# A change to a kernel

A Trainium2 kernel in raw Bass. Each change is traced through the code before it is run; then its result is given, and at the end why.

## The inputs

From the reference program:

~~~python
D_MODEL = 1024
BATCH = 1
SEQ = 1024
DEPTH = 2
DEC_BATCH = 8
DEC_SEQ = 1
PAST_LEN = 2048
PAGE_SIZE = 128
N_EVEN = (DEPTH + 1) // 2
N_ODD = DEPTH // 2
H_A = 4
DK_A = D_MODEL // 8
DV_A = D_MODEL // 8
CONV_A = 4
CHUNK_A = 64
H_B = 8
DH_B = D_MODEL // 16
Q_BLOCK = 128
FORGET_BIAS = 9.0
D_CONV = D_MODEL
CONV_C = 31
N_MEM = 256
H_X = 4
DH_X = D_MODEL // H_X
D_FF = 4 * D_MODEL
EPS = 1e-6
W_QK_A = H_A * DK_A
W_V_A = H_A * DV_A
W_B = H_B * DH_B
W_CONV_A = 2 * W_QK_A + W_V_A
OFF_ZA = W_CONV_A
OFF_AA = OFF_ZA + W_V_A
OFF_BA = OFF_AA + H_A
OFF_QB = OFF_BA + H_A
OFF_KB = OFF_QB + W_B
OFF_VB = OFF_KB + W_B
OFF_FB = OFF_VB + W_B
P_EVEN = OFF_FB + H_B
kernel_name = 'hybrid_gdn_fox_conformer_step'
F32 = jnp.float32
~~~

The reference program's inputs, by name, type and shape:

~~~text
x_prompt: float32 [1, 1024, 1024]
x_sample: float32 [8, 1, 1024]
mem_prompt: float32 [1, 256, 1024]
cache_fox_k: float32 [1, 160, 128, 8, 64]
cache_fox_v: float32 [1, 160, 128, 8, 64]
cache_fox_logf: float32 [1, 160, 128, 8]
page_table: int32 [8, 16]
state_gdn: float32 [1, 8, 4, 128, 128]
state_gdn_conv: float32 [1, 8, 3, 1536]
state_cfm_conv: float32 [1, 8, 30, 1024]
cache_mem_k: float32 [2, 8, 256, 4, 256]
cache_mem_v: float32 [2, 8, 256, 4, 256]
norm_mix: float32 [2, 1024]
w_in_e: float32 [1, 1024, 3600]
conv_a: float32 [1, 4, 1536]
a_log: float32 [1, 4]
dt_bias: float32 [1, 4]
gnorm_a: float32 [1, 128]
b_f: float32 [1, 8]
w_out_e: float32 [1, 1024, 1024]
w_pw1: float32 [1, 1024, 2048]
b_pw1: float32 [1, 2048]
w_dw: float32 [1, 31, 1024]
b_dw: float32 [1, 1024]
ln_g: float32 [1, 1024]
ln_b: float32 [1, 1024]
w_pw2: float32 [1, 1024, 1024]
norm_mem: float32 [2, 1024]
norm_x: float32 [2, 1024]
w_xq: float32 [2, 1024, 1024]
w_xkv: float32 [2, 1024, 2048]
w_xo: float32 [2, 1024, 1024]
norm_f: float32 [2, 1024]
w_up: float32 [2, 1024, 4096]
w_down: float32 [2, 4096, 1024]
norm_out: float32 [1024]
~~~

## The kernel

This version passes the check below. Parts that the changes do not touch are left out, as marked.

~~~python
from contextlib import ExitStack, contextmanager
import concourse.bass as bass
from concourse import mybir
P = 128
D = 1024
KC = D // P
SEQ, NB = 1024, 8
T = SEQ + NB
N3 = T // 3
QT = SEQ // P
PAST, PAGE = 2048, 128
NPG = PAST // PAGE
HA, HB, DHB = 4, 8, 64
HX, DHX, NMEM = 4, 256, 256
# ... lines 15 to 22 left out
AX = mybir.AxisListType
ds = bass.ds
# ... lines 25 to 46 left out
class Steps:
    def __init__(self, eng, sem):
        self.eng, self.sem, self.n, self.at = eng, sem, 0, None
    def link(self, ins):
        self.n += 1
        ins.then_inc(self.sem, 1)
        self.eng.wait_ge(self.sem, self.n if self.at is None else self.at + self.n)
    @contextmanager
    def loop(self, trips, per):
        entry = self.n
        with self.eng.Fori(0, trips) as i:
            self.at, self.n = i * per + entry, 0
            yield i
            assert self.n == per, f"{self.n} linked steps in a round, not {per}"
        self.at, self.n = None, entry + trips * per
def build(nc, xT_in, memT_in, vecs_in, wall, wgate_in, st_gconv_in, st_cconv_in, pages_in, kpool, vpool, fpool, st_gdn,
          cmk, cmv, yT, fkT, fv, flf, gdn_p, gconv, gkeep, gdn_s, cconv, ckeep, mkT, mv):
    ctx = ExitStack()
    with ctx:
        def sb(name, shape, dt=F32):
# ... lines 67 to 69 left out
        xT = sb("xT", [P, KC, T])
        hT = sb("hT", [P, KC, T])
# ... lines 72 to 74 left out
        wk = sb("wk", [P, 8850])
        vec = sb("vec", [P, NVEC])
        ident = sb("ident", [P, P])
# ... lines 78 to 88 left out
        lf = sb("lf", [P, 9, 8])
# ... lines 90 to 92 left out
        pages = wk[0:1, 8550:8550 + NB * NPG].bitcast(I32)
        pagec = sb("pagec", [P, 1], I32)
        ps = ctx.enter_context(nc.psum_tensor("ps", [P, 8, 512], F32))
        def v(name, c=0, n=1):
            return vec[:, VOFF[name][0] + c:VOFF[name][0] + c + n]
        def part(buf, off, *shape):
            n = 1
            for s in shape:
                n *= s
            flat = buf[:, off:off + n]
            if len(shape) == 1:
                return flat
            names = "abcd"[:len(shape)]
            return flat.rearrange(f"p ({' '.join(names)}) -> p {' '.join(names)}",
                                  **{a: s for a, s in zip(names[1:], shape[1:])})
        bigf = big[:, :, :].rearrange("p a b -> p (a b)")
        hTf = hT[:, :, :].rearrange("p a b -> p (a b)")
        aTf = aT[:, :, :].rearrange("p a b -> p (a b)")
        psf = ps[:, :, :].rearrange("p a b -> p (a b)")
# ... lines 112 to 120 left out
        stored = sem("stored")
# ... lines 122 to 125 left out
        S = {}
        def pool_consts(pool):
# ... lines 128 to 140 left out
            for s in range(7):
                b = 1 << s
                half = lev[:, s, :].rearrange("p (k t r) -> p k t r", t=2, r=b)[:, :, 0, :]
# ... lines 144 to 197 left out
        def act_norm(act, n, src, width, wait):
            wait(act)
            for c in range(KC):
                if c >= 2:
                    act.wait_ge(nm_add, 8 * n + c - 1)
                nc.scalar.activation(sq[:, c % 2, 0:width], src[:, c, :], ACT.Square).then_inc(nm_sq, 1)
# ... lines 204 to 213 left out
        def dve_norm(dve, n, src, dst, width, gain, wait_dst=None):
# ... lines 215 to 230 left out
        def pe_product(pe, name, pairs, src, width, wait_src):
            wait_src(pe)
            p0, g0 = PAIR0[name], GROUP0[name]
            cols = [(n * N3, N3) for n in range(3)] if width == T else [(0, width)]
            with pe.Fori(0, pairs) as i:
                for s in range(2):
                    pe.wait_ge(w_loaded[s], i * 16 + 16 * (p0 + 1))
                    for o in range(2):
                        j = 2 * s + o
                        st = (g0 + j) % 2
                        pe.wait_ge(psum_free, i * 4 + (g0 + j - 1))
                        for k in range(KC):
                            for n, (c0, cn) in enumerate(cols):
                                ins = nc.tensor.matmul(ps[:, 3 * st + n, 0:cn], w[:, s, k, o * P:(o + 1) * P],
                                                       src[:, k, c0:c0 + cn], start=(k == 0), stop=(k == KC - 1))
                        ins.then_inc(psum_ready, 1)
        def epilogue(eng, name, pairs, op):
            g0 = GROUP0[name]
            with eng.Fori(0, pairs) as i:
                for j in range(4):
                    eng.wait_ge(psum_ready, i * 4 + (g0 + j + 1))
# ... lines 252 to 254 left out
        def after(*pairs):
            def wait(eng):
                for s, n in pairs:
                    eng.wait_ge(s, n)
            return wait
        def freed(name, pairs):
            return (psum_free, GROUP0[name] + 4 * pairs)
        def store(pool, dst, src):
            n_stored[0] += 1
            pool.dma_start(dst, src).then_inc(stored, 16)
# ... lines 265 to 312 left out
        def act_gates(act):
# ... lines 314 to 319 left out
            for src, dst in ((G_GC, G_E), (G_KD, G_KD), (G_EL, G_EL)):
                nc.scalar.activation(gt[:, :, dst, :], gt[:, :, src, :], ACT.Exp).then_inc(gates_exp, 1)
        def dve_gates(dve):
# ... lines 323 to 326 left out
            bias = v("gate_bias", 0, 16).rearrange("p (a n) -> p a n", a=1).to_broadcast([P, 9, 16])
# ... lines 328 to 370 left out
        NT = 2 * QT
        def blk(n):
            return n // QT, n % QT, (n % QT + 1) * P
        def pe_fox(pe):
            with pe.Fori(0, 4) as i:
# ... lines 376 to 387 left out
                def scores(n):
                    h, t, wd = blk(n)
                    if n >= 2:
                        pe.wait_ge(fox_m, i * NT + (n - 1))
                    for c0 in range(0, wd, 512):
                        cn = min(512, wd - c0)
                        ins = nc.tensor.matmul(psf[:, (n % 2) * 1024 + c0:(n % 2) * 1024 + c0 + cn],
                                               f_q[64 * h:64 * h + 64, t * P:t * P + P],
                                               f_k[64 * h:64 * h + 64, c0:c0 + cn], start=True, stop=True)
                    ins.then_inc(fox_s, 1)
                def turn(n):
                    h, t, wd = blk(n)
                    pe.wait_ge(fox_e, i * NT + (n + 1))
                    if n:
                        pe.wait_ge(fox_ptc, i * NT + n)
# ... lines 403 to 405 left out
                def values(n):
                    h, t, wd = blk(n)
                    pe.wait_ge(fox_ptc, i * NT + (n + 1))
                    if n >= 2:
                        pe.wait_ge(fox_on, i * NT + (n - 1))
                    for kt in range(t + 1):
                        ins = nc.tensor.matmul(ps[:, 6 + n % 2, 0:64], f_pt[:, n % 2, kt * P:kt * P + P],
# ... lines 413 to 423 stand in the diff
                ins.then_inc(fox_ot, 1)
        def act_fox(act):
            act.sem_inc(fox_otc, 1)
            with act.Fori(0, 4) as i:
# ... lines 428 to 438 stand in the diff
                    nc.scalar.activation(f_pt[:, n % 2, 0:wd], psf[:, 2048:2048 + wd], ACT.Copy).then_inc(fox_ptc, 1)
                act.wait_ge(fox_ot, i + 1)
                nc.scalar.activation(aT[:, ds(i + 4, 1), 0:SEQ].rearrange("p a n -> p (a n)"), psf[:, 0:SEQ], ACT.Copy)\
                    .then_inc(fox_otc, 1)
        def pool_fox(pool):
            pool.wait_ge(*freed("q_fox", 1))
# ... lines 445 to 450 left out
        def dve_fox(dve):
            PER = NT * 3
            with S["dve"].loop(4, PER) as i:
                link, vv = S["dve"].link, nc.vector
                def soft(n):
                    h, t, wd = blk(n)
                    dve.wait_ge(fox_s, i * NT + (n + 1))
                    dve.wait_ge(fox_cbc, i * 2 + 2)
                    if n >= 2:
                        dve.wait_ge(fox_pt, i * NT + (n - 1))
                    link(vv.tensor_tensor(f_s[:, n % 2, 0:wd], psf[:, (n % 2) * 1024:(n % 2) * 1024 + wd],
                                          f_neg[:, h, 0:wd], ALU.add))
                    link(vv.tensor_tensor(f_s[:, n % 2, t * P:wd], f_s[:, n % 2, t * P:wd], neg_qk[:], ALU.add))
                    vv.tensor_reduce(f_st[:, 1, n:n + 1], f_s[:, n % 2, 0:wd], AX.X, ALU.max, negate=True)\
                        .then_inc(fox_m, 1)
                def out(n):
                    h, t, wd = blk(n)
                    dve.wait_ge(fox_o, i * NT + (n + 1))
                    link(vv.reciprocal(f_st[:, 3, n:n + 1], f_st[:, 2, n:n + 1]))
                    if n == 0:
                        dve.wait_ge(fox_otc, i + 1)
# ... lines 472 to 498 stand in the diff
            pool.wait_ge(fox_otc, 5)
            for n, src in ((0, qf), (1, kf)):
                dst = (s_q, s_k)[n]
                nc.gpsimd.tensor_copy(dst, src[:, :, SEQ:T]).then_inc(fs["small"], 1)
            pool.wait_ge(in_loaded, 80)
# ... lines 504 to 525 stand in the diff
                                          s_lft.rearrange("p (t h) -> p h t", h=HB)[:, h, :], ident[:])
            ins.then_inc(fs["lft"], 1)
            pe.wait_ge(fs["lftot"], 1)
            pe.wait_ge(fs["lfc"], 1)
            for h in range(HB):
                to = psf[:, 2048 + h * P:2048 + (h + 1) * P]
                nc.tensor.matmul(to, later[:], s_lf[:, h, :], start=True, stop=False)
                nc.tensor.matmul(to, s_tot[:, h:h + 1].to_broadcast([P, P]), page_later[:], start=False, stop=True)
            for h in range(HB):
# ... lines 535 to 551 stand in the diff
            nc.tensor.matmul(ps[:, 3, 0:64], s_mc[0:64, :].to_broadcast([64, P]), ident[0:64, 0:64], start=True, stop=True)\
                .then_inc(fs["mb"], 1)
# ... lines 554 to 626 stand in the diff
            link(vv.tensor_tensor(s_mb, ps[:, 3, 0:64].rearrange("p (b h) -> p b h", h=HB), s_sn, ALU.max))
            mb = s_mb.rearrange("p b (a h) -> p b a h", a=1).to_broadcast([P, NB, NPG, HB])
            link(vv.tensor_tensor(s_sn, s_sn, s_mb, ALU.subtract))
            vv.tensor_tensor(s_sc, s_sc, mb, ALU.subtract).then_inc(fs["sh"], 1)
            dve.wait_ge(fs["ex"], 1)
            vv.tensor_reduce(s_sum, s_sc.rearrange("p b g h -> p b h g"), AX.X, ALU.add).then_inc(fs["sum"], 1)
            dve.wait_ge(fs["ex"], 2)
            dve.wait_ge(fs["tot"], 1)
            link(vv.tensor_tensor(s_rs, ps[:, 2, 128:192].rearrange("p (b h) -> p b h", h=HB), s_sn, ALU.add))
# ... lines 636 to 657 stand in the diff
            g0 = GROUP0["conv"]
            act.wait_ge(conv_pad, 1)
            with act.Fori(0, 3) as i:
                for j in range(4):
                    st = (g0 + j) % 2
                    act.wait_ge(psum_ready, i * 4 + (g0 + j + 1))
                    nc.scalar.activation(c_tail[:, ds(i * 4 + j, 1), :].rearrange("p a n -> p (a n)"),
                                         ps[:, 3 * st + 2, N3 - NB - 3:N3], ACT.Copy)
                    nc.scalar.activation(thirds(c_raw[:, 3:T + 3]), psum_set(st), ACT.Copy).then_inc(psum_free, 1)
                    act.wait_ge(conv_done, i * 4 + (j + 1))
                    chunk = big[:, ds(i * 4 + j, 1), :].rearrange("p a n -> p (a n)")
                    nc.scalar.activation(chunk, chunk, ACT.Silu).then_inc(conv_silu, 1)
        def dve_conv(dve):
# ... lines 671 to 677 stand in the diff
                    chunk = big[:, ds(i * 4 + j, 1), :].rearrange("p a n -> p (a n)")
                    for t in range(CA):
                        tap = vec[:, ds(i * 16 + (w0 + 4 * j + t), 1)]
                        row = c_st[:, ds(i * 4 + j, 1), t, :].rearrange("p a n -> p (a n)") if t < 3 else c_raw[:, SEQ + 3:]
                        if t == 0:
                            link(vv.tensor_scalar(chunk[:, SEQ:T], row, tap, None, ALU.mult))
                            link(vv.tensor_scalar(chunk[:, 0:SEQ], c_raw[:, 0:SEQ], tap, None, ALU.mult))
                            continue
                        link(vv.scalar_tensor_tensor(out=chunk[:, SEQ:T], in0=row, scalar=tap, in1=chunk[:, SEQ:T],
                                                     op0=ALU.mult, op1=ALU.add))
                        ins = vv.scalar_tensor_tensor(out=chunk[:, 0:SEQ], in0=c_raw[:, t:t + SEQ], scalar=tap,
                                                      in1=chunk[:, 0:SEQ], op0=ALU.mult, op1=ALU.add)
# ... lines 690 to 695 stand in the diff
        def act_squares(act, src, heads, scale):
            n0 = l2_n[0]
            for h in range(heads):
                if h >= 2:
                    act.wait_ge(l2_ps, n0 + h - 1)
                nc.scalar.activation(sq[:, h % 2, :], src[:, h, :], ACT.Square).then_inc(l2_sq, 1)
# ... lines 702 to 720 left out
        gd = {n: sem("gd_" + n) for n in ("st", "bc", "n", "p", "dt", "ex", "kt", "vt", "kb", "lt", "l", "lc", "ed",
# ... lines 722 to 733 left out
        def per_token(kind):
            return cst[:, :, kind, :].rearrange("p a (h n) -> p a h n", n=1).to_broadcast([P, 2, HA, P])
        def split(ap):
            return ap.rearrange("p (a h) n -> p a h n", a=2)
        def over8(m):
            return m.rearrange("p (a n) -> p a n", a=1).to_broadcast([P, 2 * HA, P])
# ... lines 740 to 746 stand in the diff
                    .then_inc(gd["st"], 1)
                pool.wait_ge(gd["kt"], i + 1)
# ... lines 749 to 751 left out
                for s in range(1, 7):
                    if s == 1:
                        pool.wait_ge(gd["ed"], i * 7 + 1)
# ... lines 755 to 760 stand in the diff
                for x in xs:
                    ins = op(x)
                ins.then_inc(gd[done], 1)
            with pe.Fori(0, QT // 2) as i:
# ... lines 765 to 774 left out
                each(lambda x: nc.tensor.transpose(P67[:, x, :], vS[:, x, :], ident[:]), "vt")
                pe.wait_ge(gd["lt"], i + 1)
                each(lambda x: nc.tensor.transpose(P01[:, x, :], LT[:, x, :], ident[:]), "l")
                for s in range(1, 7):
# ... lines 779 to 789 stand in the diff
                    mm(P01[:, x, :], E_[:, x, :], vb[:, x, :], start=True, stop=True)
                each(lambda x: mm(P23[:, x, :], kbg[:, x, :], E_[:, x, :], start=True, stop=True), "u")
                pe.wait_ge(gd["uc"], i * 2 + 2)
                for a in range(2):
                    hs = range(4 * a, 4 * a + 4)
                    pe.wait_ge(gd["s"], i * 2 + (a + 1))
# ... lines 796 to 801 stand in the diff
                        ins = mm(P45[:, 4 + x % 4, :], vn[:, x, :], AT[:, x, :], start=False, stop=True)
                    ins.then_inc(gd["o"], 1)
        def act_gdn(act):
            act.sem_inc(gd["oc"], 1)
            with act.Fori(0, QT // 2) as i:
                act.wait_ge(gd["p"], i * 4 + 2)
                nc.scalar.activation(ktok, P67, ACT.Copy).then_inc(gd["kt"], 1)
                act.wait_ge(gd["dt"], i + 1)
                nc.scalar.activation(DT, DT, ACT.Exp).then_inc(gd["ex"], 1)
                act.wait_ge(gd["l"], i + 1)
                nc.scalar.activation(L_, P01, ACT.Copy).then_inc(gd["lc"], 1)
# ... lines 813 to 818 stand in the diff
                for a in range(2):
                    act.wait_ge(gd["o"], i * 2 + (a + 1))
                    nc.scalar.activation(big[:, 8:12, ds(i * 256 + a * P, P)], P45[:, 4:8, :], ACT.Copy)\
                        .then_inc(gd["oc"], 1)
        def dve_gdn(dve):
# ... lines 824 to 827 left out
            with S["dve"].loop(QT // 2, 16) as i:
# ... lines 829 to 843 left out
                dve.wait_ge(gd["ex"], i + 1)
# ... lines 845 to 854 left out
                vv.tensor_tensor(D_, over8(ident[:, :]), D_, ALU.subtract).then_inc(gd["ed"], 1)
# ... lines 856 to 874 left out
        NS = HA * NB
# ... lines 876 to 908 left out
        def dve_gdn_rows(dve):
# ... lines 910 to 920 left out
            pr = ps[:, 6, 0:2 * NS].rearrange("p (h b t) -> p h b t", b=NB, t=2)
# ... lines 922 to 924 left out
            vv.tensor_tensor(cols[:, 8:12], g_qk, pr[:, :, :, 1], ALU.add).then_inc(gs["vn"], 1)
# ... lines 926 to 969 left out
        xa = {n: sem("xa_" + n) for n in ("mem", "kd", "vd", "q", "qs", "s", "m", "e", "p", "t", "tc", "o", "oc", "col",
# ... lines 971 to 993 left out
        def pool_cross(pool, l, norm_mem):
            pool.dma_start(m_raw, memT_in).then_inc(xa["mem"], 16)
            pool.wait_ge(*freed(f"mk{l}", 2))
            store(pool, mkT[l].rearrange("(c p) m -> p c m", p=P), m_k)
            pool.wait_ge(*freed(f"mv{l}", 2))
            store(pool, mv[l].rearrange("(t p) n -> p t n", p=P), m_v)
            pool.wait_ge(*freed(f"xq{l}", 2))
# ... lines 1001 to 1004 left out
            def ring_loop(src, done, used):
                with pool.Fori(0, NB // 2) as r:
                    for s in range(2):
                        pool.wait_ge(xa["free"], r * 2 + (16 * l + used + s + 1))
                        pool.dma_start(x_ring[:, s], src[l, ds(r * 2 + s, 1)].rearrange("a (t p) n -> p (a t) n", p=P))\
                            .then_inc(xa[f"{done}{s}"], 16)
            ring_loop(cmk, "ring", 0)
            ring_loop(cmv, "vr", NB)
        def pe_cross(pe, l):
            mm = nc.tensor.matmul
            def scores(r, e):
                pe.wait_ge(xa["qs"], r * 2 + (8 * l + e + 1))
                pe.wait_ge(xa["e"], r * 2 + (8 * l + e + 1))
                for h in range(HX):
                    for c in range(2):
                        ins = mm(psf[:, e * 1024 + h * 256:e * 1024 + h * 256 + 256], x_q[:, e, 2 * h + c, :],
                                 m_k[:, 2 * h + c, :], start=(c == 0), stop=(c == 1))
                ins.then_inc(xa["s"], 1)
# ... lines 1023 to 1037 left out
            pe.wait_ge(*freed(f"xq{l}", 2))
# ... lines 1039 to 1050 left out
            nc.tensor.transpose(ps[0:32, 2, 0:P], r_mx.rearrange("p b h -> p (b h)"), ident[:]).then_inc(xa["mt"], 1)
# ... lines 1052 to 1056 left out
            pe.wait_ge(xa["pr"], l + 1)
            with pe.Fori(0, NB // 2) as r:
                for s in range(2):
                    pe.wait_ge(xa[f"vr{s}"], r * 16 + 16 * (4 * l + 1))
                    pe.wait_ge(xa["pvc"], r * 2 + (8 * l + s + 1))
# ... lines 1062 to 1066 left out
                    ins.then_inc(xa["pv"], 1)
            pe.wait_ge(xa["pvc"], 8 * l + 2 + NB)
        def act_cross(act, l):
            if l == 0:
                for k, n in (("e", 2), ("tc", 1), ("oc", 2), ("pvc", 2)):
                    act.sem_inc(xa[k], n)
            with act.Fori(0, 4) as r:
# ... lines 1074 to 1079 left out
                for e in range(2):
# ... lines 1081 to 1084 left out
                    nc.scalar.activation(hT[:, :, ds(r * 256 + e * P, P)], psf[:, 3072:4096].rearrange("p (c n) -> p c n", n=P),
                                         ACT.Copy).then_inc(xa["oc"], 1)
            with act.Fori(0, NB) as b:
                act.wait_ge(xa["qbc"], b + (8 * l + 1))
                nc.scalar.activation(r_col, aT[:, :, ds(b + SEQ, 1)].rearrange("p c a -> p (c a)"), ACT.Copy)\
                    .then_inc(xa["col"], 1)
                act.wait_ge(xa["qb"], b + (8 * l + 1))
                nc.scalar.activation(r_qb, psf[:, 0:D], ACT.Copy).then_inc(xa["q"], 1)
            act.wait_ge(xa["sh"], l + 1)
            nc.scalar.activation(r_sc, r_sc, ACT.Exp).then_inc(xa["ex"], 1)
            with act.Fori(0, NB // 2) as r:
                for s in range(2):
                    act.wait_ge(xa["pv"], r * 2 + (8 * l + s + 1))
                    nc.scalar.activation(hT[:, :, ds(r * 2 + (SEQ + s), 1)].rearrange("p c a -> p (c a)"),
                                         ps[:, 4 + s, 0:KC], ACT.Copy).then_inc(xa["pvc"], 1)
        def dve_cross(dve, l):
            vv = nc.vector
            with S["dve"].loop(4, 2) as r:
                link = S["dve"].link
                for e in range(2):
                    dve.wait_ge(xa["s"], r * 2 + (8 * l + e + 1))
                    vv.tensor_reduce(x_st[:, e, 0, :], psf[:, e * 1024:e * 1024 + 1024].rearrange("p (h n) -> p h n", h=HX),
                                     AX.X, ALU.max, negate=True).then_inc(xa["m"], 1)
                for e in range(2):
                    dve.wait_ge(xa["e"], r * 2 + (8 * l + e + 3))
                    link(vv.reciprocal(x_st[:, e, 2, :], x_st[:, e, 1, :]))
                    rs = x_st[:, e, 2, :].rearrange("p (h n) -> p h n", n=1).to_broadcast([P, HX, NMEM])
                    vv.tensor_tensor(x_p[:, e], x_p[:, e], rs, ALU.mult).then_inc(xa["p"], 1)
            link = S["dve"].link
            dve.wait_ge(xa["oc"], 8 * l + 10)
            if l == 0:
                dve.sem_inc(xa["qbc"], 1)
                dve.sem_inc(xa["free"], 2)
            with S["dve"].loop(NB // 2, 2) as r:
                link = S["dve"].link
                for s in range(2):
                    dve.wait_ge(xa["q"], r * 2 + (8 * l + s + 1))
                    dve.wait_ge(xa[f"ring{s}"], r * 16 + 16 * (4 * l + 1))
                    dve.wait_ge(xa["qbc"], r * 2 + (8 * l + s + 1))
                    link(vv.tensor_tensor(r_prod, x_ring[:, s], r_qb.rearrange("p (a n) -> p a n", a=1).to_broadcast([P, 2, D]),
                                          ALU.mult))
                    dve.sem_inc(xa["free"], 1)
                    vv.tensor_reduce(r_sc[:, ds(r * 2 + s, 1), :, :].rearrange("p a m h -> p (a m h)"),
                                     r_prod.rearrange("p m (h n) -> p (m h) n", n=DHX), AX.X, ALU.add).then_inc(xa["qbc"], 1)
            link = S["dve"].link
            dve.wait_ge(xa["qbc"], 8 * l + 9)
            vv.tensor_reduce(r_mx, r_sc.rearrange("p b m h -> p b h m"), AX.X, ALU.max).then_inc(xa["mx"], 1)
            dve.wait_ge(xa["mt"], l + 1)
            vv.tensor_reduce(r_mc[0:32, :], ps[0:32, 2, 0:P], AX.X, ALU.max).then_inc(xa["mc"], 1)
            dve.wait_ge(xa["mb"], l + 1)
# ... lines 1135 to 1137 left out
            vv.tensor_tensor(r_sc, r_sc, over_mem(r_mb), ALU.subtract).then_inc(xa["sh"], 1)
            dve.wait_ge(xa["ex"], l + 1)
            vv.tensor_reduce(r_sum, r_sc.rearrange("p b m h -> p b h m"), AX.X, ALU.add).then_inc(xa["sum"], 1)
            dve.wait_ge(xa["tot"], l + 1)
            link(vv.reciprocal(r_rs, ps[:, 2, 128:160].rearrange("p (b h) -> p b h", h=HX)))
            vv.tensor_tensor(r_sc, r_sc, over_mem(r_rs), ALU.mult).then_inc(xa["pr"], 1)
            with dve.Fori(0, NB) as b:
                dve.wait_ge(xa["pv"], b + (8 * l + 1))
                dve.sem_inc(xa["free"], 1)
# ... lines 1147 to 1168 left out
        cm = {n: sem("cm_" + n) for n in ("pad", "st", "glu", "sg", "out", "sum", "ps", "mean", "bc", "cp", "xc", "silu")}
# ... lines 1170 to 1175 left out
        def pool_conformer(pool):
            pool.wait_ge(*freed("xo0", 2))
# ... lines 1178 to 1180 left out
        def act_pw1(act):
# ... lines 1182 to 1186 left out
            with act.Fori(0, 4) as i:
                for j in range(4):
# ... lines 1189 to 1193 left out
                    else:
                        act.wait_ge(cm["glu"], i * 2 + (j - 1))
                        nc.scalar.activation(thirds(d_sg[:, j - 2, :]), psum_set((g0 + j) % 2), ACT.Sigmoid,
                                             bias=vec[:, ds(i * 2 + (b0 + 8 + j - 2), 1)]).then_inc(psum_free, 1)
        def dve_conformer(dve):
            vv, g0 = nc.vector, GROUP0["pw1"]
            w0, bd = VOFF["w_dw"][0], VOFF["b_dw"][0]
            dve.sem_inc(cm["glu"], 2)
            dve.wait_ge(cm["st"], 16)
            with S["dve"].loop(4, 2 * 34) as i:
                link = S["dve"].link
                for j in range(2):
# ... lines 1206 to 1213 left out
                    bias = vec[:, ds(c + bd, 1)]
# ... lines 1215 to 1234 left out
            ins.then_inc(cm["sum"], 1)
# ... lines 1236 to 1238 left out
        def pe_mean(pe):
            pe.wait_ge(cm["sum"], 1)
# ... lines 1241 to 1249 left out
        def act_mean(act):
            act.wait_ge(cm["ps"], 1)
            nc.scalar.activation(sm[:, 0:9], ps[:, 6, 0:9], ACT.Copy, scale=1.0 / D).then_inc(cm["mean"], 1)
            act.wait_ge(cm["bc"], 1)
            nc.scalar.activation(rbc, psf[:, 0:T], ACT.Copy).then_inc(cm["cp"], 1)
        def act_swish(act):
            for c in range(KC):
                act.wait_ge(nm_out, 40 + c + 1)
                nc.scalar.activation(hT[:, c, :], hT[:, c, :], ACT.Silu, bias=v("ln_b", c)).then_inc(cm["silu"], 1)
# ... lines 1259 to 1272 left out
        def _(pool):
            S["pool"] = Steps(pool, pool_steps)
            pool_consts(pool)
            pool_fox(pool)
            store(pool, fkT.rearrange("(c p) t -> p c t", p=P), kf)
            store(pool, fv[0:SEQ, :].rearrange("(t p) n -> p t n", p=P), vf)
            store(pool, fv[SEQ:T, :], vs)
            store(pool, flf[0:SEQ, :].rearrange("(t p) n -> p t n", p=P), lf[:, 0:QT, :])
            store(pool, flf[SEQ:T, :], lf[P - NB:P, QT, :])
            pool_fox_rows(pool)
# ... lines 1283 to 1291 stand in the diff
            pool.wait_ge(gn["u"], 4)
            pool_cross(pool, 0, 1)
            pool_conformer(pool)
            pool.wait_ge(cm["out"], 8)
            store(pool, cconv, glu[:, :, GW - (CC - 1) - NB:GW])
            pool.wait_ge(stored, 16 * n_stored[0])
# ... lines 1298 to 1300 left out
            pool.wait_ge(stored, 16 * n_stored[0])
        @block.scalar
        def _(act):
            S["act"] = Steps(act, act_steps)
            act.wait_ge(consts_ready, 1)
            act_norm(act, 0, xT, T, after((in_loaded, 80)))
            act_values(act)
            epilogue(act, "k_fox", 1, copy_to(kf))
            epilogue(act, "q_fox", 1, copy_to(qf, float(DHB) ** -0.5))
            act_gates(act)
            act_fox(act)
# ... lines 1312 to 1317 stand in the diff
            act.wait_ge(gs["vn"], 1)
            act_squares(act, big[:, 8:12, :], HA, 1.0 / P)
            def cross(l):
                act_norm(act, M_NORM[l], m_raw, NMEM, after((xa["mem"], 16 * (l + 1))))
                act_memory(act, l)
                act_norm(act, X_NORM[l], xT, T, after())
# ... lines 1324 to 1340 left out
        def _(dve):
            S["dve"] = Steps(dve, dve_steps)
            dve.wait_ge(consts_ready, 1)
            dve_norm(dve, 0, xT, hT, T, "norm_mix0")
            dve_gates(dve)
# ... lines 1346 to 1356 stand in the diff
                dve_cross(dve, l)
                residual(dve, f"xo{l}", 2)
            def mlp(l):
                dve_norm(dve, F_NORM[l], xT, hT, T, f"norm_f{l}")
# ... lines 1361 to 1372 left out
        def _(pe):
            pe.wait_ge(consts_ready, 1)
            pe_norm(pe, 0, T)
            pe_values(pe)
            pe_product(pe, "k_fox", 1, hT, T, after())
            pe_product(pe, "q_fox", 1, hT, T, after())
# ... lines 1379 to 1386 stand in the diff
            pe_head_norm(pe)
            pe_product(pe, "out", 2, aT, T, after((gn["u"], HA), (fs["out"], 2)))
            def cross(l):
                pe_norm(pe, M_NORM[l], NMEM)
                pe_product(pe, f"mk{l}", 2, m_n, NMEM, after((nm_out, 8 * (M_NORM[l] + 1))))
                pe_mem_values(pe, l)
                pe.wait_ge(*freed(f"mv{l}", 2))
# ... lines 1394 to 1479 left out
~~~

## The check

Each version is built for the chip and then run in the instruction-level simulator with its race detector on. The run must end, and the outputs must be finite and agree with the reference within bounds. A version can fail by a data race, a semaphore race, a deadlock, NaN or inf, wrong values, a read of memory that it has not written, or a refusal by the build. The simulator fills memory that was never written with NaN and refuses most reads of bytes that still belong to an earlier tile.

## Change 1, to the kernel above

~~~diff
--- before.py
+++ after.py
@@ -413,11 +413,14 @@
                                                vf[:, kt, ds(i * P + h * 64, 64)], start=(kt == 0), stop=(kt == t))
                     ins.then_inc(fox_o, 1)
                 scores(0)
+                scores(1)
                 for n in range(NT):
-                    if n + 1 < NT:
-                        scores(n + 1)
                     turn(n)
-                    values(n)
+                    if n + 2 < NT:
+                        scores(n + 2)
+                    if n:
+                        values(n - 1)
+                values(NT - 1)
                 pe.wait_ge(fox_on, i * NT + NT)
                 for t in range(QT):
                     ins = nc.tensor.transpose(psf[:, t * P:t * P + P], f_o[:, t, :], ident[:])
@@ -428,11 +431,16 @@
                 for h in range(2):
                     act.wait_ge(fox_cb, i * 2 + (h + 1))
                     nc.scalar.activation(f_neg[:, h, :], psf[:, 0:SEQ], ACT.Copy, scale=-1.0).then_inc(fox_cbc, 1)
-                for n in range(NT):
+                def exps(n):
                     h, t, wd = blk(n)
                     act.wait_ge(fox_m, i * NT + (n + 1))
                     nc.scalar.activation(f_s[:, n % 2, 0:wd], f_s[:, n % 2, 0:wd], ACT.Exp, bias=f_st[:, 1, n:n + 1],
                                          accum_out=f_st[:, 2, n:n + 1]).then_inc(fox_e, 1)
+                exps(0)
+                for n in range(NT):
+                    if n + 1 < NT:
+                        exps(n + 1)
+                    h, t, wd = blk(n)
                     act.wait_ge(fox_pt, i * NT + (n + 1))
                     if n >= 2:
                         act.wait_ge(fox_o, i * NT + (n - 1))
@@ -472,27 +480,32 @@
                     vv.tensor_scalar(f_o[:, t, h * 64:h * 64 + 64], ps[:, 6 + n % 2, 0:64],
                                      f_st[:, 3, n:n + 1], None, ALU.mult).then_inc(fox_on, 1)
                 soft(0)
+                soft(1)
                 for n in range(NT):
-                    if n + 1 < NT:
-                        soft(n + 1)
-                    out(n)
-        fs_names = ("small", "turned", "lf", "lft", "lftot", "lfc", "bias", "col", "qb", "qc", "ring0", "ring1", "free", "sc",
-                    "snp", "sn", "mx", "mt", "mc", "mb", "sh", "ex", "sum", "tot", "pr", "vring0", "vring1", "pv", "pvc", "out")
+                    if n + 2 < NT:
+                        soft(n + 2)
+                    if n:
+                        out(n - 1)
+                out(NT - 1)
+        fs_names = ("small", "turned", "lf", "lft", "lftot", "lfc", "bias", "biasc", "qb", "qbc", "ring0", "ring1", "free",
+                    "snp", "snc", "back", "sn", "mx", "mt", "mc", "mb", "sh", "ex", "sum", "tot", "pr", "vring0", "vring1", "pvc", "out")
         fs = {n: sem("fs_" + n) for n in fs_names}
-        s_ring = part(aTf, 0, 2, 4, 512)
-        s_q, s_k, s_v = (part(wk, 7000 + 32 * n, 4, NB) for n in range(3))
-        s_qb = part(wk, 0, 512)
+        xTf = xT[:, :, :].rearrange("p a b -> p (a b)")
+        s_ring = part(xTf, 0, 2, 4, 512)
+        s_qb = part(xTf, 4096, NB, 512)
+        s_pr = part(xTf, 4096, NB, NPG, HB)
+        s_o = part(xTf, 5120, NB, 8)
+        s_pv = part(xTf, 5184, 4, NB)
+        s_sn = part(xTf, 8192, NB, HB)
+        s_q, s_k, s_v = (part(wk, o, 4, NB) for o in (6240, 6272, 7768))
         s_prod = part(wk, 512, 2048)
         s_sc = part(wk, 2560, NB, NPG, HB)
         s_lft = part(wk, 3584, 1024)
         s_lf = part(wk, 4608, HB, P)
         s_tot = part(wk, 5632, HB)
-        s_col = part(wk, 5640, 4)
         s_qk = part(wk, 5648, 32)
-        s_sn, s_mx, s_mb, s_sum, s_rs, s_cq = (part(wk, 5700 + 64 * n, NB, HB) for n in range(6))
+        s_mx, s_mb, s_sum, s_rs, s_cq = (part(wk, 5764 + 64 * n, NB, HB) for n in range(5))
         s_mc = part(wk, 6100, 1)
-        s_o = part(wk, 6104, NB, 8)
-        s_pv = part(wk, 6200, 4, NB)
         def heads_even_odd(ap, odd):
             return ap.rearrange("p b (c t) -> p t c b", t=2)[:, odd]
         def pool_fox_rows(pool):
@@ -504,22 +517,36 @@
             pool.indirect_dma_start(out=s_lft, out_offset=None, in_=fpool.rearrange("g t h -> g (t h)"),
                                     in_offset=bass.IndirectOffsetOnAxis(ap=pagec[:, 0:1].bitcast(mybir.dt.uint32), axis=0))\
                 .then_inc(fs["lf"], 16)
-            def page_loop(src, done, used):
-                with pool.Fori(0, 16) as r:
-                    for s in range(2):
-                        pool.wait_ge(fs["free"], r * 2 + (s + 1 + used))
-                        for g in range(4):
-                            pg = pool.value_load(pages[0:1, ds(r * 8 + (4 * s + g), 1)], min_val=0,
-                                                 max_val=src.shape[0] - 1)
-                            pool.dma_start(s_ring[:, s, g, :], src[ds(pg, 1)].rearrange("a p n -> p (a n)"))\
-                                .then_inc(fs[f"{done}{s}"], 16)
-            page_loop(kpool, "ring", 0)
-            page_loop(vpool, "vring", 32)
+        def load_pages(eng, src, r, s, done):
+            for g in range(4):
+                pg = eng.value_load(pages[0:1, ds(r * 8 + (4 * s + g), 1)], min_val=0, max_val=src.shape[0] - 1)
+                eng.dma_start(s_ring[:, s, g, :], src[ds(pg, 1)].rearrange("a p n -> p (a n)"))\
+                    .then_inc(fs[f"{done}{s}"], 16)
+        def pool_key_pages(pool):
+            with pool.Fori(0, 16) as r:
+                for s in range(2):
+                    pool.wait_ge(fs["free"], r * 2 + (s + 1))
+                    load_pages(pool, kpool, r, s, "ring")
+        def pool_value_pages(pool, i, u):
+            for s in range(2):
+                pool.wait_ge(fs["free"], i * 8 + (2 * u + s + 33))
+                load_pages(pool, vpool, i * 4 + u, s, "vring")
         def pe_fox_rows(pe):
             pe.wait_ge(fox_otc, 5)
+            pe.wait_ge(fs["small"], 2)
+            def queries(half):
+                for b in range(4):
+                    for c in range(4):
+                        ins = nc.tensor.matmul(ps[:, b, c * P:(c + 1) * P],
+                                               s_q[:, c, 4 * half + b:4 * half + b + 1].to_broadcast([P, P]), ident[:],
+                                               start=True, stop=True)
+                ins.then_inc(fs["qb"], 1)
+            queries(0)
             for c in range(4):
                 ins = nc.tensor.transpose(ps[:, 7, c * NB:(c + 1) * NB], vs[:, c * P:(c + 1) * P], ident[0:NB, 0:NB])
             ins.then_inc(fs["turned"], 1)
+            pe.wait_ge(fs["qbc"], 1)
+            queries(1)
             pe.wait_ge(fs["lf"], 16)
             for h in range(HB):
                 ins = nc.tensor.transpose(psf[:, 2048 + h * P:2048 + (h + 1) * P],
@@ -535,17 +562,16 @@
                 ins = nc.tensor.matmul(ps[:, 6, h * NB:(h + 1) * NB], lf[:, QT, h:h + 1].to_broadcast([P, P]),
                                        ident[:, P - NB:P], start=True, stop=True)
             ins.then_inc(fs["bias"], 1)
-            with pe.Fori(0, NB) as b:
-                pe.wait_ge(fs["col"], b + 1)
-                for c in range(4):
-                    ins = nc.tensor.matmul(ps[:, 0, c * P:(c + 1) * P], s_col[:, c:c + 1].to_broadcast([P, P]), ident[:],
-                                           start=True, stop=True)
-                ins.then_inc(fs["qb"], 1)
             pe.wait_ge(fs["snp"], 1)
+            pe.wait_ge(fs["qbc"], 2)
             for t in range(2):
                 ins = nc.tensor.matmul(ps[:, 1 + 2 * t, 0:32], ones[64 * t:64 * t + 64, :], s_qk[64 * t:64 * t + 64, :],
                                        start=True, stop=True)
             ins.then_inc(fs["sn"], 1)
+            pe.wait_ge(fs["biasc"], 2)
+            pe.wait_ge(fs["snc"], 1)
+        def pe_fox_soft(pe):
+            pe.wait_ge(*freed("z", 1))
             pe.wait_ge(fs["mx"], 1)
             nc.tensor.transpose(ps[0:64, 2, 0:P], s_mx.rearrange("p b h -> p (b h)"), ident[:]).then_inc(fs["mt"], 1)
             pe.wait_ge(fs["mc"], 1)
@@ -554,73 +580,67 @@
             pe.wait_ge(fs["sum"], 1)
             nc.tensor.matmul(ps[:, 2, 128:192], ones[:], s_sum.rearrange("p b h -> p (b h)"), start=True, stop=True)\
                 .then_inc(fs["tot"], 1)
-            pe.wait_ge(fs["pr"], 1)
-            with pe.Fori(0, 4) as r:
-                for e in range(2):
-                    pe.wait_ge(fs["pvc"], r * 2 + (e + 1))
-                    for q in range(4):
-                        pe.wait_ge(fs[f"vring{q % 2}"], r * 256 + 64 * (2 * e + q // 2 + 1))
-                        for g in range(4):
-                            pg = 4 * q + g
-                            for c in range(4):
-                                ins = nc.tensor.matmul(
-                                    ps[:, e, 2 * c:2 * c + 2], s_ring[:, q % 2, g, c * P:(c + 1) * P],
-                                    s_sc[:, ds(r * 2 + e, 1), pg, 2 * c:2 * c + 2].rearrange("p a h -> p (a h)"),
-                                    start=(pg == 0 and c == 0), stop=(pg == NPG - 1), skip_group_check=True)
-                        ins.then_inc(fs["pv"], 1)
+        def pe_fox_values(pe, i, e, q):
+            pe.wait_ge(fs[f"vring{q % 2}"], i * 256 + 64 * (2 * e + q // 2 + 1))
+            for g in range(4):
+                pg = 4 * q + g
+                for c in range(4):
+                    ins = nc.tensor.matmul(ps[:, 6 + e, 2 * c:2 * c + 2], s_ring[:, q % 2, g, c * P:(c + 1) * P],
+                                           s_pr[:, ds(i * 2 + e, 1), pg, 2 * c:2 * c + 2].rearrange("p a h -> p (a h)"),
+                                           start=(pg == 0 and c == 0), stop=(pg == NPG - 1), skip_group_check=True)
+            ins.then_inc(fs["free"], 1)
         def act_fox_rows(act):
+            act.wait_ge(fs["qb"], 1)
+            nc.scalar.activation(s_qb[:, 0:4, :], ps[:, 0:4, :], ACT.Copy).then_inc(fs["qbc"], 1)
             act.wait_ge(fs["lft"], 1)
             nc.scalar.activation(s_lf.rearrange("p h t -> p (h t)"), psf[:, 2048:3072], ACT.Copy).then_inc(fs["lfc"], 1)
-            act.wait_ge(fs["small"], 2)
-            link = S["act"].link
-            with act.Fori(0, NB) as b:
-                act.wait_ge(fs["qc"], b + 1)
-                nc.scalar.activation(s_col, s_q[:, :, ds(b, 1)].rearrange("p c a -> p (c a)"), ACT.Copy)\
-                    .then_inc(fs["col"], 1)
-                act.wait_ge(fs["qb"], b + 1)
-                nc.scalar.activation(s_qb, ps[:, 0, :], ACT.Copy).then_inc(fs["sc"], 1)
+            act.wait_ge(fs["qb"], 2)
+            nc.scalar.activation(s_qb[:, 4:8, :], ps[:, 0:4, :], ACT.Copy).then_inc(fs["qbc"], 1)
+            act.wait_ge(fs["bias"], 1)
+            act.wait_ge(fs["lftot"], 1)
+            nc.scalar.activation(s_lft, psf[:, 2048:3072], ACT.Copy).then_inc(fs["biasc"], 1)
+            nc.scalar.activation(s_cq, ps[:, 6, 0:64].rearrange("p (h b) -> p b h", b=NB), ACT.Copy).then_inc(fs["biasc"], 1)
+        def act_fox_soft(act):
             act.wait_ge(fs["sh"], 1)
             nc.scalar.activation(s_sc, s_sc, ACT.Exp).then_inc(fs["ex"], 1)
             nc.scalar.activation(s_sn, s_sn, ACT.Exp).then_inc(fs["ex"], 1)
-            act.sem_inc(fs["pvc"], 2)
-            with act.Fori(0, 4) as r:
-                for e in range(2):
-                    act.wait_ge(fs["pv"], r * 8 + (4 * (e + 1)))
-                    nc.scalar.activation(s_o[:, ds(r * 2 + e, 1), :].rearrange("p a n -> p (a n)"), ps[:, e, 0:8], ACT.Copy)\
-                        .then_inc(fs["pvc"], 1)
+        def act_fox_values(act, i, e):
+            act.wait_ge(fs["free"], i * 8 + (4 * e + 38))
+            nc.scalar.activation(s_o[:, ds(i * 2 + e, 1), :].rearrange("p a n -> p (a n)"), ps[:, 6 + e, 0:8], ACT.Copy)\
+                .then_inc(fs["pvc"], 1)
         def dve_fox_rows(dve):
             link, vv = S["dve"].link, nc.vector
             dve.wait_ge(fs["turned"], 1)
             link(vv.tensor_copy(s_v, ps[:, 7, 0:32].rearrange("p (c b) -> p c b", b=NB)))
-            dve.wait_ge(fs["lf"], 16)
-            vv.tensor_reduce(s_tot, s_lft.rearrange("p (t h) -> p h t", h=HB), AX.X, ALU.add).then_inc(fs["lftot"], 1)
             dve.wait_ge(fs["small"], 2)
             vv.tensor_tensor(s_qk, s_q.rearrange("p c b -> p (c b)"), s_k.rearrange("p c b -> p (c b)"), ALU.mult)\
                 .then_inc(fs["snp"], 1)
-            dve.sem_inc(fs["qc"], 1)
-            dve.sem_inc(fs["free"], 2)
-            with S["dve"].loop(NB, 4) as b:
-                link = S["dve"].link
-                dve.wait_ge(fs["sc"], b + 1)
-                for q in range(4):
-                    dve.wait_ge(fs[f"ring{q % 2}"], b * 128 + 64 * (q // 2 + 1))
-                    dve.wait_ge(fs["free"], b * 4 + (q + 2))
-                    link(vv.tensor_tensor(s_prod.rearrange("p (g n) -> p g n", g=4), s_ring[:, q % 2, :, :],
-                                          s_qb.rearrange("p (a n) -> p a n", a=1).to_broadcast([P, 4, 512]), ALU.mult))
-                    vv.tensor_reduce(s_sc[:, ds(b, 1), 4 * q:4 * q + 4, :].rearrange("p a g h -> p (a g h)"),
-                                     s_prod.rearrange("p (x n) -> p x n", n=DHB), AX.X, ALU.add).then_inc(fs["free"], 1)
-                dve.sem_inc(fs["qc"], 1)
-            link = S["dve"].link
-            dve.wait_ge(fs["bias"], 1)
+            dve.wait_ge(fs["lf"], 16)
+            vv.tensor_reduce(s_tot, s_lft.rearrange("p (t h) -> p h t", h=HB), AX.X, ALU.add).then_inc(fs["lftot"], 1)
+            dve.wait_ge(fs["sn"], 1)
+            for t in range(2):
+                ins = vv.tensor_copy(heads_even_odd(s_sn, t), ps[:, 1 + 2 * t, 0:32].rearrange("p (c b) -> p c b", b=NB))
+                if t == 0:
+                    link(ins)
+            ins.then_inc(fs["snc"], 1)
+        def dve_key_scores(dve, i, j, link):
+            vv = nc.vector
+            for s in range(2):
+                q = 2 * (j % 2) + s
+                dve.wait_ge(fs[f"ring{s}"], i * 256 + 64 * (j + 1))
+                dve.wait_ge(fs["free"], i * 8 + (2 * j + s + 2))
+                link(vv.tensor_tensor(s_prod.rearrange("p (g n) -> p g n", g=4), s_ring[:, s, :, :],
+                                      s_qb[:, ds(i * 2 + j // 2, 1), :].to_broadcast([P, 4, 512]), ALU.mult))
+                vv.tensor_reduce(s_sc[:, ds(i * 2 + j // 2, 1), 4 * q:4 * q + 4, :].rearrange("p a g h -> p (a g h)"),
+                                 s_prod.rearrange("p (x n) -> p x n", n=DHB), AX.X, ALU.add).then_inc(fs["free"], 1)
+        def dve_fox_soft(dve):
+            link, vv = S["dve"].link, nc.vector
             dve.wait_ge(fs["free"], 34)
-            link(vv.tensor_copy(s_cq, ps[:, 6, 0:64].rearrange("p (h b) -> p b h", b=NB)))
-            link(vv.tensor_tensor(s_sc, s_sc, psf[:, 2048:3072].rearrange("p (h b g) -> p b g h", h=HB, b=NB), ALU.add))
+            dve.wait_ge(fs["biasc"], 2)
+            link(vv.tensor_tensor(s_sc, s_sc, s_lft.rearrange("p (h b g) -> p b g h", h=HB, b=NB), ALU.add))
             cq = s_cq.rearrange("p b (a h) -> p b a h", a=1).to_broadcast([P, NB, NPG, HB])
             link(vv.tensor_tensor(s_sc, s_sc, cq, ALU.add))
             vv.tensor_reduce(s_mx, s_sc.rearrange("p b g h -> p b h g"), AX.X, ALU.max).then_inc(fs["mx"], 1)
-            dve.wait_ge(fs["sn"], 1)
-            for t in range(2):
-                link(vv.tensor_copy(heads_even_odd(s_sn, t), ps[:, 1 + 2 * t, 0:32].rearrange("p (c b) -> p c b", b=NB)))
             dve.wait_ge(fs["mt"], 1)
             vv.tensor_reduce(s_mc[0:64, :], ps[0:64, 2, 0:P], AX.X, ALU.max).then_inc(fs["mc"], 1)
             dve.wait_ge(fs["mb"], 1)
@@ -636,22 +656,22 @@
             link(vv.reciprocal(s_rs, s_rs))
             link(vv.tensor_tensor(s_sn, s_sn, s_rs, ALU.mult))
             rs = s_rs.rearrange("p b (a h) -> p b a h", a=1).to_broadcast([P, NB, NPG, HB])
-            vv.tensor_tensor(s_sc, s_sc, rs, ALU.mult).then_inc(fs["pr"], 1)
-            with dve.Fori(0, 32) as r:
-                dve.wait_ge(fs["pv"], r + 1)
-                dve.sem_inc(fs["free"], 1)
-            dve.wait_ge(fs["pvc"], 2 + NB)
+            vv.tensor_tensor(s_pr, s_sc, rs, ALU.mult).then_inc(fs["pr"], 1)
+        def dve_fox_out(dve):
+            link, vv = S["dve"].link, nc.vector
+            dve.wait_ge(fs["pvc"], NB)
             for t in range(2):
                 half = slice(64 * t, 64 * t + 64)
                 link(vv.tensor_tensor(s_pv[half], s_v[half], heads_even_odd(s_sn, t)[half], ALU.mult))
                 vv.tensor_tensor(aT[half, 4:8, SEQ:T], s_pv[half], s_o.rearrange("p b (c t) -> p t c b", t=2)[half, t],
                                  ALU.add).then_inc(fs["out"], 1)
         conv_done, conv_st, conv_pad, conv_silu = (sem("conv_" + n) for n in ("done", "st", "pad", "silu"))
-        c_raw = part(wk, 0, T + 3)
+        c_raw = part(wk, 6400, T + 3)
         c_tail = part(wk, 7800, 12, 3 + NB)
         c_st = part(wk, 7932, 12, 3, NB)
         def pool_conv(pool):
-            pool.wait_ge(fs["out"], 2)
+            pool.wait_ge(stored, 16 * 5)
+            pool.wait_ge(fs["turned"], 1)
             nc.gpsimd.memset(c_raw[:, 0:3], 0.0).then_inc(conv_pad, 1)
             pool.dma_start(c_st, st_gconv_in).then_inc(conv_st, 16)
         def act_conv(act):
@@ -671,7 +691,9 @@
             vv, g0, w0 = nc.vector, GROUP0["conv"], VOFF["conv_a"][0]
             dve.wait_ge(stored, 16 * 5)
             dve.wait_ge(conv_st, 16)
-            with S["dve"].loop(3, 4 * 7) as i:
+            dve.wait_ge(fs["qbc"], 2)
+            dve.sem_inc(fs["free"], 2)
+            with S["dve"].loop(3, 4 * 9) as i:
                 link = S["dve"].link
                 for j in range(4):
                     dve.wait_ge(psum_free, i * 4 + (g0 + j + 1))
@@ -690,6 +712,9 @@
                         if t < 3:
                             link(ins)
                     ins.then_inc(conv_done, 1)
+                    dve_key_scores(dve, i, j, link)
+            for j in range(4):
+                dve_key_scores(dve, 3, j, S["dve"].link)
         l2_sq, l2_ps, l2_rt = sem("l2_sq"), sem("l2_ps"), sem("l2_rt")
         l2_n = [0]
         l_st, l_rc = part(wk, 2100, 72), part(wk, 2180, 72)
@@ -740,7 +765,9 @@
         def pool_gdn(pool):
             pool.wait_ge(*freed("z", 1))
             pool.wait_ge(l2_rt, 2)
+            pool.wait_ge(fs["pr"], 1)
             with pool.Fori(0, QT // 2) as i:
+                pool_value_pages(pool, i, 0)
                 pool.wait_ge(gd["s"], i * 2 + 1)
                 nc.gpsimd.tensor_copy(cst, gt[:, ds(i * 2, 2), :, :]).then_inc(gd["st"], 1)
                 nc.gpsimd.tensor_copy(split(vS), big[:, 8:12, ds(i * 256, 256)].rearrange("p h (a n) -> p a h n", a=2))\
@@ -755,6 +782,9 @@
                     elif s >= 3:
                         pool.wait_ge(gd["x"], i * 6 + (s - 2))
                     nc.gpsimd.tensor_tensor(B_[s % 2], L_, over8(lev[:, s, :]), ALU.mult).then_inc(gd["b"], 1)
+                    if s in (3, 4, 5):
+                        pool_value_pages(pool, i, s - 2)
+        V_AT = {1: ((0, 0), (0, 1)), 2: ((0, 2), (0, 3)), 3: ((1, 0), (1, 1)), 4: ((1, 2), (1, 3))}
         def pe_gdn(pe):
             mm = nc.tensor.matmul
             def each(op, done, xs=range(2 * HA)):
@@ -779,11 +809,15 @@
                     pe.wait_ge(gd["b"], i * 6 + s)
                     pe.wait_ge(gd["ed"], i * 7 + s)
                     each(lambda x: mm(P01[:, x, :], B_[s % 2][:, x, :], E_[:, x, :], start=True, stop=True), "x")
+                    if s in V_AT:
+                        pe_fox_values(pe, i, *V_AT[s][0])
                     pe.wait_ge(gd["xc"], i * 6 + s)
                     if s < 6:
                         for x in range(2 * HA):
                             mm(P45[:, x, :], X_[:, x, :], D_[:, x, :], start=True, stop=True)
                     each(lambda x: mm(P23[:, x, :], D_[:, x, :], X_[:, x, :], start=True, stop=True), "e")
+                    if s in V_AT:
+                        pe_fox_values(pe, i, *V_AT[s][1])
                 pe.wait_ge(gd["ed"], i * 7 + 7)
                 pe.wait_ge(gd["kb"], i * 2 + 2)
                 for x in range(2 * HA):
@@ -796,6 +830,7 @@
                     each(lambda x: mm(P45[:, x % 4, :], wT[:, x, :], S_[:, x % 4, :], start=True, stop=True), "ws", hs)
                     pe.wait_ge(gd["vn"], i * 2 + (a + 1))
                     pe.wait_ge(gd["oc"], i * 2 + (a + 1))
+                    pe.wait_ge(fs["pvc"], i * 2 + 2)
                     for x in hs:
                         mm(P67[:, x % 4, :], kd[:, x, :], vn[:, x, :], start=True, stop=True)
                         mm(P45[:, 4 + x % 4, :], S_[:, x % 4, :], qg[:, x, :], start=True, stop=False)
@@ -813,6 +848,10 @@
                 for s in range(1, 7):
                     act.wait_ge(gd["x"], i * 6 + s)
                     nc.scalar.activation(X_, P01, ACT.Copy).then_inc(gd["xc"], 1)
+                    if s == 3:
+                        act_fox_values(act, i, 0)
+                    if s == 5:
+                        act_fox_values(act, i, 1)
                 act.wait_ge(gd["u"], i + 1)
                 nc.scalar.activation(u_, P01, ACT.Copy).then_inc(gd["uc"], 1)
                 nc.scalar.activation(wT, P23, ACT.Copy).then_inc(gd["uc"], 1)
@@ -1283,9 +1322,12 @@
             store(pool, gkeep, st_gconv_in.rearrange("p c j b -> p c (j b)")[:, :, NB:])
             store(pool, ckeep.rearrange("p c (b j) -> p c b j", b=NB), st_cconv_in[:, :, :, 1:])
             pool_conv(pool)
+            pool_key_pages(pool)
             pool.wait_ge(conv_silu, 12)
             store(pool, gconv, c_tail)
             pool_gdn(pool)
+            pool.wait_ge(fs["out"], 2)
+            pool.dma_start(xT[:], xT_in).then_inc(fs["back"], 16)
             pool_gdn_rows(pool)
             pool.wait_ge(gs["out"], 1)
             store(pool, gdn_s, st.rearrange("p b h n -> p (b h) n"))
@@ -1312,6 +1354,7 @@
             act_fox_rows(act)
             act_conv(act)
             epilogue(act, "z", 1, lambda i, j, st: nc.scalar.activation(at_chunk(aT, i * 4 + j), psum_set(st), ACT.Silu))
+            act_fox_soft(act)
             act_squares(act, big, 8, 1.0)
             act_gdn(act)
             l2_n[0] = 8
@@ -1346,11 +1389,15 @@
             dve_fox(dve)
             dve_fox_rows(dve)
             dve_conv(dve)
+            dve_fox_soft(dve)
             dve_norm_gates(dve)
             dve_gdn(dve)
+            dve_fox_out(dve)
             dve_gdn_rows(dve)
             dve_head_norm(dve)
             def cross(l):
+                if l == 0:
+                    dve.wait_ge(fs["back"], 16)
                 residual(dve, ("out", "pw2")[l], 2)
                 dve_norm(dve, M_NORM[l], m_raw, m_n, NMEM, f"norm_mem{l}")
                 dve_norm(dve, X_NORM[l], xT, hT, T, f"norm_x{l}")
@@ -1379,8 +1426,9 @@
             pe_gates(pe)
             pe_fox(pe)
             pe_fox_rows(pe)
-            pe_product(pe, "conv", 3, hT, T, after((fs["pvc"], 2 + NB)))
+            pe_product(pe, "conv", 3, hT, T, after())
             pe_product(pe, "z", 1, hT, T, after())
+            pe_fox_soft(pe)
             pe_squares(pe, 0, 8)
             pe_gdn(pe)
             pe_gdn_rows(pe)
~~~

### Trace

1. Hunks in order.
 - `pe_fox`: two scores ahead, values one behind.
 - `act_fox`: `exps(n + 1)` before the copy of n.
 - `dve_fox`: `soft(n + 2)`, `out(n - 1)`. Then names; `s_ring`, `s_qb`, `s_o`, `s_pv`, `s_sn` move into xT, where `s_pr` is new; `s_q`, `s_k`, `s_v` move in wk.
 - Page loads become helpers.
 - `pe_fox_rows`: two `queries` halves on banks 0-3; soft and value parts split off, values on banks 6 and 7.
 - ACT and DVE rows split likewise, with `biasc`, `snc`, `qbc`.
 - `c_raw` moves to wk 6400; the conv loop takes key scores, 4*9 links.
 - GDN carries value pages, with `pvc` waits.
 - Main blocks: reordered calls, xT reloaded under `back`, the conv product loses its `pvc` wait.

2. Fox handshake. Does the deeper pipeline close a cycle?
 - PE: s0, s1, turn0, s2, turn1, s3, values0. ACT: e0, e1, copy0, e2, copy1. DVE: soft0, soft1, soft2, soft3, out0.
 - e2 needs soft2, which needs s2 and `fox_pt` 1; both follow turn0. turn1 needs e2 (count 2, i.e. `exps(1)`) and copy0.
 - Middle, n=8: copy8 waits `fox_o` 7, values6, issued in PE trip 7. values7 waits `fox_on` 6, out5, issued in DVE trip 6.
 - Last: values15 waits `fox_on` 14, out13, in DVE trip 14. out15 follows.
 No cycle.

3. Fox buffers.
 - scores(n+2) overwrites the half of n after `fox_m` n+1.
 - soft(n+2) overwrites `f_s[n%2]` after `fox_pt` n+1.
 - copy n overwrites `f_pt[n%2]` after values(n-2).
 - At the next i, soft0 and soft1 carry no `fox_pt` wait, but out15 waited for the last `fox_o`, and turns precede values on PE, whose matmuls complete in program order.
 - Links: two in soft, one in out, 16 trips, equal to `NT * 3`.

4. Extents. xT holds 8*1032 = 8256 columns. `s_ring` 0-4096, `s_qb` 4096-8192, `s_sn` 8192-8256 fit exactly. `s_pr` 4096-5120, `s_o` to 5184 and `s_pv` to 5216 reuse `s_qb`. `s_pr` is written after `free` 34, when every key multiply has finished. In wk, `s_k` ends at 6304, `c_raw` spans 6400-7435, `s_v` 7768-7800, `c_tail` starts at 7800, `c_st` ends at 8220. No overlap among the printed names.

5. `pe_fox_rows` banks.
 - `queries(0)` fills banks 0-3 after `fox_otc` 5 and `small` 2; ACT copies [P,4,512] out, `qbc` 1. `queries(1)` waits for it. Each matmul starts and stops at once, so a later start in the bank loses no sum.
 - The broadcast column against `ident` gives q along the free axis, and `s_qb[:, 4:8, :]` gets the second half.
 - Banks 4 and 5: transposes, then `lfc`, then bias, then ACT copies to `s_lft` after `lftot` 1 and `bias` 1. Both old readers of `s_lft` are covered.
 - Banks 1 and 3: the row tiles write after `qbc` 2.
 - The exit waits `biasc` 2 and `snc` 1 replace the conv product's removed wait, covering banks 0-5.
 ACT's waits (qb 1, lft, qb 2, bias) take lft before qb 2, while PE raises qb 2 first, but of ACT's copies PE needs only `qbc` 1 to reach both, so no deadlock.

6. Is the second `s_sn` copy, with no link, visible to DVE later? It increments `snc`; PE waits for that before conv, conv raises `psum_ready`, ACT raises `psum_free`, and `dve_conv` waits on that. Ordered.

7. Conv links: 2+2+2+1 = 7, plus 2 from `dve_key_scores`, is 9. The last tap writes `chunk`; the following multiply writes `s_prod` at 512-2560, away from the moved `c_raw`. Key rounds: 12 in the loop, 4 after, 16 in all. For r=5 (i=1, j=1): batch 2, q 2 and 3, ring wait 256+128 = 384 = 64*6. Matches pages r*8+4s+g.

8. `free` values. DVE adds 2, then 32 reduces, total 34. First multiply waits 2, second 3, last (i=3, j=3, s=1) 24+6+1+2 = 33. Value loads wait 33 and 34 at i=0, u=0, and `pr` beforehand. PE increments begin only after `vring`, so the two producers never overlap. ACT's e=0 wait 38 = 34+4, e=1 wait 42. Next i starts at 41 and 42, slots 0 and 1 after values 7 and 8. Counts close.

9. Does the GDN mix deadlock? PE at s=2 needs u=1. Pool at s=3 waits `x` 1, posts `b`, then needs `free` 35 and 36 from PE s=1. PE s=3 needs u=2, which Pool loads at s=4 after `x` 2 and 37, 38 from PE s=2. PE s=4 needs u=3, loaded at Pool s=5 after 39, 40. Each producer is earlier. ACT at s=3 waits for values PE finished in s=2; at s=5, those of s=4.

10. Banks 6 and 7 in GDN. Can values at s=1 land while `P67` from "vt" is still being read? PE has waited for `ed` i*7+1; whether the vb operation precedes that `ed` on DVE is in lines left out. At the far end, `pvc` i*2+2 guards reuse of `P67`. The start flag only on pg 0, c 0 clears the bank once and the other columns overwrite, as the Trainium skill's PSUM page describes for disjoint columns; the interleaved matmuls use other banks.

11. Soft part. Bank 2 takes mt, then tot after `sum`, banks 2-3 after `freed("z", 1)`. After `tot`, PE goes on to `pe_squares`, whose bank is left out, while DVE reads bank 2 for `s_rs`. No printed conflict.

12. Early `pool_conv`: `stored` 80 and `turned` 1 cover the stores and the read of `vs`. DVE waits `conv_st`. ACT waits `conv_pad`.

13. xT restored: Pool waits `out` 2, which follows `pvc` 8 and the last reads of `s_sn`, `s_o`, `s_pv`. DVE waits `back` 16 before `residual`; later xT readers follow it through the memory norm. `pages` at wk 8550 and `s_v` must now survive GDN; the layout of the GDN buffers is left out, and no printed buffer reaches them.

14. Weighing: no printed fault. The riskiest new access is the value accumulation in banks 6 and 7 inside GDN, held by `ed`, `pvc` and `free`; the left-out `P67` reader stays open. The forecast is a pass.

Verdict before the run: it passes the check (chance of passing: 72 in 100).

### Result

The version failed with a semaphore race.

~~~text
SemaphoreRace: Pool (I-233) waits for semaphore $106 stored >= 80, which can be met by Pool (I-218) (incremented it to 16), Pool (I-219) (incremented it to 32), Pool (I-220) (incremented it to 48), Pool (I-221) (incremented it to 64), Pool (I-222) (incremented it to 80) and also by Pool (I-220) (incremented it to 48), Pool (I-221) (incremented it to 64), Pool (I-222) (incremented it to 80), Pool (I-230) (incremented it to 96), Pool (I-231) (incremented it to 112): on hardware the wait may pass after either.
~~~

## Trying a fix

In `pool_conv` the Pool waits for `stored` >= 80, five stores of 16. I-218 to I-222 are likely the `fkT`, two `fv` and two `flf` stores; I-230 and I-231, reaching 96 and 112, are likely `gkeep` and `ckeep`, issued before that wait. Completions across DMA engines are unordered, so their increments can fill the 80 while an early store still reads. The change added the wait and moved the page loads behind these two stores. Formerly the loads' `free` waits held `gkeep` back until DVE had received ring pages queued after the five stores. `dve_conv` makes the same 80 wait. Waiting before `gkeep` makes the sixth increment follow the fifth, which serves both waiters.

~~~diff
--- before.py
+++ after.py
@@ -671,5 +671,4 @@
         c_st = part(wk, 7932, 12, 3, NB)
         def pool_conv(pool):
-            pool.wait_ge(stored, 16 * 5)
             pool.wait_ge(fs["turned"], 1)
             nc.gpsimd.memset(c_raw[:, 0:3], 0.0).then_inc(conv_pad, 1)
@@ -1320,4 +1319,5 @@
             store(pool, flf[SEQ:T, :], lf[P - NB:P, QT, :])
             pool_fox_rows(pool)
+            pool.wait_ge(stored, 16 * 5)
             store(pool, gkeep, st_gconv_in.rearrange("p c j b -> p c (j b)")[:, :, NB:])
             store(pool, ckeep.rearrange("p c (b j) -> p c b j", b=NB), st_cconv_in[:, :, :, 1:])
~~~

At the moved wait only five stores are issued, so 80 means all five. `gkeep` and `ckeep` come after it, so DVE's 80 is safe too; `gconv` still follows `conv_silu`. The memset and the `c_st` load remain behind the wait, and the five stores need no later step, so no cycle arises. What may still fail is hidden: the left-out reader of `P67`, or a GDN buffer over `s_v`. Chance of passing: 66 in 100.

The patched version passed the check.

The run confirms that the moved wait clears the race at the Pool's 80 wait and that no other fault shows in the check; the patched version was not run on a chip. The patch cures the fault for the Pool's wait; DVE's was never reported or tested alone. It gives up the overlap of the `gkeep` and `ckeep` stores with the five before them.

## Why change 1 failed

The deciding rule is on the Trainium skill's DMA page: a DMA's engines finish independently, completion is not first in, first out, and DMAs in flight on one semaphore can fill each other's count. An increment that a wait did not count is safe when ordered after the wait or after the increments it counted; here those of `gkeep` and `ckeep` were neither for the Pool's wait.

Before the change, the `free` waits in the page loads most likely gave the second order, for `dve_conv`'s wait; the Pool's own wait did not exist, since `pool_conv` waited for `fs["out"]`. A chip has the race too; which source bytes it would damage is not printed.

The trace in hindsight. Step 12 went wrong: "`stored` 80 and `turned` 1 cover the stores and the read of `vs`." It took the threshold as proof that five particular stores had landed, without counting the stores already issued. The context of the last Pool hunk shows `store(pool, gkeep, ...)` and `store(pool, ckeep, ...)` ahead of `pool_conv(pool)`, and `store` always uses the one semaphore. Seven increments of 16 against a wait for 80, with the page loads now behind all of them, show the race before the run.

Step 1 reported the main blocks as reordered calls and never set the new `stored` wait beside its producers, nor asked what the page loads had ordered for the wait in `dve_conv`. Step 8 did ask which producers could meet a threshold for `free`, and its counts hold; the same question was not put to `stored`. The handshake and link counts of steps 2, 3, 7 and 9 hold, though step 2 writes `e2` where count 2 means `exps(1)`, its e1. The last sentence of step 4 is too wide: `l_st` at 2100 and `l_rc` at 2180 lie inside `s_prod`, 512-2560. That overlap plays no part in this failure.

To carry over. When a change adds a wait on a semaphore shared by several DMAs, or moves work that stood between them, count every increment that can be issued before the wait passes; a total above the threshold, with nothing ordering the later ones behind the wait or behind the intended ones, means the wait does not prove that the intended DMAs have landed.
